# A change to a kernel

A Trainium2 kernel in raw Bass. Each change is traced through the code before it is run; then its result is given, and at the end why.

## The inputs

From the reference program:

~~~python
D_MODEL = 2048
BATCH = 1
SEQ = 512
DEPTH = 1
D_MIX = D_MODEL
NSA_HEADS = 8
NSA_KV_HEADS = 2
NSA_GROUP = NSA_HEADS // NSA_KV_HEADS
NSA_HEAD_DIM = 128
NSA_WIDTH = NSA_HEADS * NSA_HEAD_DIM
NSA_KV_WIDTH = NSA_KV_HEADS * NSA_HEAD_DIM
CMP_BLOCK = 32
CMP_STRIDE = 16
SLC_BLOCK = 64
SLC_TOP_N = 16
WINDOW = 512
SLC_QBLK = 64
WIN_QBLK = 128
RWKV_WIDTH = D_MIX - NSA_WIDTH
RWKV_HEAD_DIM = 64
RWKV_HEADS = RWKV_WIDTH // RWKV_HEAD_DIM
DECAY_LORA = 64
AAA_LORA = 64
SHIFT_COLS = 3 * RWKV_WIDTH + DECAY_LORA + AAA_LORA
NUM_BUCKETS = 32
MAX_DISTANCE = 1024
NORM_EPS = 1e-6
RWKV_GN_EPS = 64e-5
COL_Q = NSA_WIDTH
COL_KV = 6 * NSA_KV_WIDTH
COL_GATE = 3 * NSA_HEADS
COL_ZA = NSA_WIDTH
COL_ZB = RWKV_WIDTH
IN_COLS = COL_Q + COL_KV + COL_GATE + COL_ZA + SHIFT_COLS + COL_ZB
DEPTH_2 = 2
CHUNK = 64
Q_BLOCK = 128
N_MIXERS = 2
EPS = 1e-6
A_HEADS = 16
A_NOPE = 128
A_ROPE = 64
A_QK = A_NOPE + A_ROPE
A_V = 128
A_Q_LORA = 512
A_KV_LORA = 512
A_WIDTH = A_HEADS * A_V
def setup_inputs(seed=0):
    out = dict(first_inputs(seed))
    for name, value in second_inputs(seed + 1).items():
        if name != "x":
            out[name + "_2"] = value
    return out
def setup_inputs(seed=0):
    import zlib
    import numpy as np
    out = dict(_drawn_inputs(seed))
    spreads = {}
    factors = {'cmp_pos_k': 8.0,
     'rwkv_ln_b': 3.672,
     'a_norm_2': 8.0,
     'a_q_norm_2': 8.0,
     'a_kv_norm_2': 8.0,
     'a_q_gain_2': 8.0,
     'a_k_gain_2': 8.0,
     'b_norm_2': 4.89,
     'b_q_gain_2': 8.0,
     'b_k_gain_2': 8.0,
     'b_lambda_q2_2': 36.07,
     'b_lambda_k2_2': 9.693,
     'b_subln_2': 178.058,
     'b_lambda_q1_2': 2.824,
     'b_lambda_k1_2': 5.071}
    for name, (base, spread) in spreads.items():
        noise = np.random.default_rng([zlib.crc32(name.encode()), seed]).standard_normal(out[name].shape)
        drawn = base * np.exp(spread * noise) if base else spread * noise
        out[name] = __import__('jax').numpy.asarray(drawn.astype(out[name].dtype))
    for name, factor in factors.items():
        out[name] = (out[name] * factor).astype(out[name].dtype)
    return out
~~~

## The kernel

This version passes the check below. Parts that the changes do not touch are left out, as marked.

~~~python
from contextlib import ExitStack, contextmanager
import numpy as np
import concourse.bass as bass
from concourse import mybir
F32 = mybir.dt.float32
F32R = mybir.dt.float32r
I32 = mybir.dt.int32
ALU = mybir.AluOpType
ACT = mybir.ActivationFunctionType
AX = mybir.AxisListType.X
P = 128
T = 512
# ... lines 13 to 37 left out
BH = 8
# ... lines 39 to 44 left out
CONST = dict(ident=128, ones=128, bones=128, swap=128, flip=128, cen=128, eye=64, mt=256,
             lev=(1 + len(LEVELS)) * 64, cmask=2, rst=512, freq=1)
def const_cols():
    at, out = 0, {}
# ... lines 49 to 52 left out
def constants():
# ... lines 54 to 57 left out
        at, w = cols[name]
        c[:, at:at + w] = a
    put("ident", np.eye(P))
    put("ones", 1.0)
# ... lines 62 to 101 left out
        at = base
# ... lines 103 to 118 left out
def aligned(nc):
    return (nc.sbuf_base + 31) // 32 * 32
class Kernel:
    def __init__(self, nc, ctx, dram):
        self.nc, self.ctx, self.d = nc, ctx, dram
        cc, nconst = const_cols()
        at = [aligned(nc)]
        self.RES = self.sb("RES", [P, KT, T])
        at.append(aligned(nc))
        self.XH = self.sb("XH", [P, KT, T], F32R)
        at.append(aligned(nc))
        self.XL = self.sb("XL", [P, KT, T], F32R)
        self.RESR = nc.alloc_sbuf_tensor_at("RESR", [P, KT, T], F32R, offset=at[0])
        self.XHF = nc.alloc_sbuf_tensor_at("XHF", [P, KT, T], F32, offset=at[1])
        self.XLF = nc.alloc_sbuf_tensor_at("XLF", [P, KT, T], F32, offset=at[2])
        self.XHT, self.XLT = ([x[:, c, :] for c in range(KT)] for x in (self.XH, self.XL))
# ... lines 135 to 145 stand in the diff
        self.PSB = [ctx.enter_context(nc.psum_tensor(f"PS{i}", [P, T], F32)) for i in range(8)]
        self.PROJ = nc.dram_tensor("proj_scratch", [NPROJ, P, T], F32).ap()
        self.RESD = nc.dram_tensor("residual_scratch", [KT, P, T], F32).ap()
        self.MIXD = [nc.dram_tensor(f"mixed_scratch_{x}", [KT, P, T], F32).ap() for x in ("hi", "lo")]
        self.FBIAS = nc.dram_tensor("bias_scratch", [NH, T + P], F32).ap()
        self.nw = 0
        self.RAWR = [self.AR[:, j * 8 * P:(j + 1) * 8 * P] for j in range(4)]
        self.cc = cc
        self.scoped = None
        self.dump_res = False
# ... lines 156 to 166 left out
    def sb(self, name, shape, dt=F32):
        return self.ctx.enter_context(self.nc.sbuf_tensor(name, shape, dt))
    def sem(self, name):
        if self.scoped is None:
            return self.ctx.enter_context(self.nc.semaphore(name))
        self.scoped.append(self.nc.alloc_semaphore(name=name))
# ... lines 173 to 180 left out
    def c(self, name, a=0, b=None):
        at, n = self.cc[name]
# ... lines 183 to 185 left out
    def arena(self, *sizes):
        at, out = 0, []
        for n in sizes:
            out.append(self.AR[:, at:at + n])
# ... lines 190 to 194 left out
def f32(ap):
    return ap.bitcast(F32)
def param_parts(d):
# ... lines 198 to 202 left out
    for b, table in ((0, ROWS0), (1, ROWS1)):
        at = 0
        for name, n in table:
# ... lines 206 to 217 left out
            out += [(at + r, b, cc, src) for r, cc, src in parts]
            at += n
    return out
def start(k, st, res_out):
    nc, d, B, C = k.nc, k.d, k.PSB, k.c
    _, xa, tm, dg, ra, cols = k.arena(8 * T, TB * D, 4 * T, TB * P, 2 * P, 16)
    X = xa.rearrange("p (b n) -> p b n", n=D)
    TM = [tm[:, j * T:(j + 1) * T] for j in range(4)]
# ... lines 226 to 248 left out
    def low(engine, c, done):
        engine.tensor_tensor(k.XL[:, c, :], TM[c % 4], f32(k.XH[:, c, :]), ALU.subtract).then_inc(done, 1)
    with nc.Block() as block:
        @block.sync
        def _(sp):
            split = k.cc["bones"][0]
# ... lines 255 to 258 left out
            for n, (r, b, cc, src) in enumerate(parts):
                m, w = src.shape
                sp.dma_start(rows[r:r + m, b, cc:cc + w], src).then_inc(r_in if n else g_in, 16)
# ... lines 262 to 278 left out
        def _(pe):
# ... lines 280 to 290 left out
            for b in range(TB):
                pe.wait_ge(diag, b + 1)
                nc.tensor.matmul(RSB[:, b * P:(b + 1) * P], C("ones"), DG[:, b, :], start=True, stop=True).then_inc(spread, 1)
# ... lines 294 to 306 left out
        def _(act):
            A = nc.scalar.activation
            def copy(n):
# ... lines 310 to 312 left out
                A(to, frm, ACT.Copy).then_inc(a_copied, 1)
            def to_high(c):
                act.wait_ge(scaled, c + 1)
                A(k.XH[:, c, :], TM[c % 4], ACT.Copy).then_inc(high, 1)
# ... lines 317 to 335 left out
        def _(dve):
# ... lines 337 to 342 left out
            def scale(c):
# ... lines 344 to 348 left out
                V.scalar_tensor_tensor(out=TM[c % 4], in0=k.RES[:, c, :], scalar=k.prm("pre_g", c), in1=RSB[:, :], op0=ALU.mult, op1=ALU.mult).then_inc(scaled, 1)
# ... lines 350 to 375 left out
class Stream:
# ... lines 377 to 384 left out
    def add(self, w, c0, k0, nk, width=P):
        return self.pieces(nk, [(w[k0 * P:(k0 + nk) * P, c0:c0 + width], width)])
    def pieces(self, nk, parts):
        n = len(self.units)
        self.filled[n % 4] += 16 * len(parts)
        self.units.append((parts, nk, sum(width for _, width in parts), self.filled[n % 4]))
# ... lines 391 to 404 left out
        at = 0
# ... lines 406 to 408 left out
    def split_high(self, act, n):
# ... lines 410 to 414 left out
        self.nc.scalar.activation(self.shaped(self.high, n), self.shaped(self.raw, n), ACT.Copy).then_inc(self.s_high, 1)
    def split_low(self, dve, n):
# ... lines 417 to 419 left out
        self.nc.vector.tensor_tensor(self.shaped(self.low, n), self.shaped(self.raw, n), f32(self.shaped(self.high, n)), ALU.subtract).then_inc(self.s_low, 1)
# ... lines 421 to 424 left out
        mm = self.nc.tensor.matmul
# ... lines 426 to 436 left out
        mm = self.nc.tensor.matmul
# ... lines 438 to 451 left out
        mm = self.nc.tensor.matmul
# ... lines 453 to 462 left out
        mm = self.nc.tensor.matmul
# ... lines 464 to 471 left out
def layer1_tiles(st, w):
# ... lines 473 to 482 left out
    for h in range(NH):
        if h + 1 < NH:
            order.append(("query", Q0 + h + 1, (h + 1) * P))
        order.append(("za", ZA0 + h, c_za + h * P))
# ... lines 487 to 499 left out
        self.at = [0, 0, at]
# ... lines 501 to 514 left out
def nsa(k, st, tiles, ntile, res_out):
    nc, d = k.nc, k.d
    B, C = k.PSB, k.c
# ... lines 518 to 524 left out
    FB = VTF[:, 0:T + P]
# ... lines 526 to 529 left out
    PTC, TM = room.take(T), room.take(T)
# ... lines 531 to 572 left out
    with nc.Block() as block:
        @block.sync
        def _(sp):
            extra = {}
            def later(u, f):
                extra.setdefault(u, []).append(f)
# ... lines 579 to 650 left out
        def _(pe):
# ... lines 652 to 688 left out
            def turned_values(n):
# ... lines 690 to 694 left out
                src = TM if n == 4 else EV[:, n % 2, :]
# ... lines 696 to 758 left out
        def _(act):
# ... lines 760 to 765 left out
            def sigmoid(t):
# ... lines 767 to 769 left out
                if kind == "gates":
                    A(TM[0:NGATE, :], bank[0:NGATE, :], ACT.Sigmoid).then_inc(a_sig, 1)
# ... lines 772 to 780 left out
            def copy(n):
# ... lines 782 to 785 left out
                if br == 2:
                    w = wid(n)
                    A(PTC[0:w, tb * P:(tb + 1) * P], B[2 + n % 2][0:w, 0:P], ACT.Copy).then_inc(s_pt, 1)
                else:
                    A(PT[br][:, 0:tb + 1, tb * P:(tb + 1) * P], B[2 + n % 2][:, 0:(tb + 1) * P].rearrange("p (b t) -> p b t", t=P), ACT.Copy).then_inc(s_pt, 1)
            def high(h):
# ... lines 792 to 794 left out
                A(r32(HL[:, 0, :]), TM, ACT.Copy).then_inc(s_xh, 1)
            act.wait_ge(z0, 4)
            for n, name in enumerate(("pos_k", "pos_v")):
                A(KV[n][:, 2, 0:CMP], k.PRM[:, PC[name]:PC[name] + CMP], ACT.Copy).then_inc(pos_c, 1)
# ... lines 799 to 824 left out
        def _(dve):
            V = nc.vector
            TTn, STT, TS = V.tensor_tensor, V.scalar_tensor_tensor, V.tensor_scalar
            def evac(t):
# ... lines 829 to 854 left out
                else:
                    dve.wait_ge(a_sig, sigmoids.index(t) + 1)
                    if kind == "gates":
                        V.tensor_copy(TM[0:NGATE, :], TM[0:NGATE, :]).then_inc(evac_d, 1)
# ... lines 859 to 921 left out
            def output(h):
# ... lines 923 to 926 left out
                TTn(TM, B[4 + h % 2][:, :], Z[:, h % 2, :], ALU.mult).then_inc(s_out, 1)
            def low(h):
                dve.wait_ge(s_xh, h + 1)
                TTn(r32(HL[:, 1, :]), TM, HL[:, 0, :], ALU.subtract).then_inc(s_xl, 1)
# ... lines 931 to 975 left out
def rwkv(k, st, tiles, first, OU):
# ... lines 977 to 985 left out
    AR = k.STG
# ... lines 987 to 997 left out
    SQ = take(T)
    VB = SQ
# ... lines 1000 to 1009 left out
    C, B = k.c, k.PSB
# ... lines 1011 to 1059 left out
    with nc.Block() as block:
        @block.sync
        def _(sp):
# ... lines 1063 to 1084 left out
            def spill(i):
                E.wait(sp, i, "dve.xl")
                for x, buf in enumerate((SQ, Z)):
# ... lines 1088 to 1139 left out
        def _(pe):
# ... lines 1141 to 1295 left out
            def variances(i):
                E.wait(pe, i, "act.sqy")
                for b in range(TB):
                    last = mm(B[5][:, 2 * b:2 * b + 2], SQ[:, blk(b)], C("cmask"), start=True, stop=True)
# ... lines 1300 to 1389 left out
        def _(act):
# ... lines 1391 to 1423 left out
            def spread(i):
                N.wait(act, i, "dve.nrec", "pe.ss")
                N.did(A(RB.rearrange("p (b e f) -> p b e f", b=TB, e=2), wide(RQ[:, 0, :, :]), ACT.Copy), "act", "rb")
# ... lines 1427 to 1433 left out
            def token_major(i, n, x):
                N.wait(act, i, "pe.t" + x)
                S.wait(act, i - 1, "pe.y")
                N.did(A(TOK[:, n, :, :], B[6 if x in "AB" else 7][:, :].rearrange("p (c f) -> p c f", f=CH), ACT.Copy), "act", "tok" + x)
            def out_copy(i):
                S.wait(act, i, "pe.yf")
                E.wait(act, i - 1, "act.xh", "dve.xl")
                E.did(A(Y, B[5][:, :], ACT.Copy), "act", "yy")
            def out_squares(i):
                E.wait(act, i, "pe.cen")
                E.wait(act, i - 1, "pe.vt")
                if 1 <= i <= NPAIR - KEPT:
                    act.wait_ge(o_spill, 32 * i)
                E.did(A(SQ, B[7][:, :], ACT.Square), "act", "sqy")
                E.did(A(Y, B[7][:, :], ACT.Copy), "act", "yc")
# ... lines 1449 to 1451 left out
            def out_spread(i):
                E.wait(act, i, "dve.vrec", "pe.var")
                E.did(A(VB.rearrange("p (b e f) -> p b e f", b=TB, e=2), wide(RQ[:, 2, :, :]), ACT.Copy), "act", "vb")
            def high(i):
                E.wait(act, i, "dve.yz")
                if i < NPAIR - KEPT:
                    E.wait(act, i, "pe.vt")
                    x = r32(SQ)
# ... lines 1460 to 1462 left out
                E.did(A(x, Y, ACT.Copy), "act", "xh")
# ... lines 1464 to 1484 left out
            for i in range(NPAIR):
# ... lines 1486 to 1488 left out
                for l in levels:
                    for h in halves:
# ... lines 1491 to 1493 left out
                        S.did(A(X[:, HC * h:HC * h + HC, :], B[h][:, 0:HC * CH].rearrange("p (c f) -> p c f", f=CH), ACT.Copy), "act", f"xc{h}{l}")
# ... lines 1495 to 1498 left out
                    if l == 2 and tail:
                        out_squares(i - 1)
# ... lines 1501 to 1509 left out
                S.did(A(TOK[:, 0, :, :], B[7][:, :].rearrange("p (c f) -> p c f", f=CH), ACT.Copy), "act", "uvc")
# ... lines 1511 to 1514 left out
                for h in halves:
                    S.wait(act, i, f"pe.pt{h}")
                    S.wait(act, i - 1, "pe.y")
                    S.did(A(P1TA[:, HC * h:HC * h + HC, :, :], B[h][:, :].rearrange("p (c j f) -> p c j f", j=2, f=CH), ACT.Copy), "act", f"ptc{h}")
# ... lines 1519 to 1534 left out
            out_squares(i)
# ... lines 1536 to 1541 left out
        def _(dve):
# ... lines 1543 to 1546 left out
            TTn(M[:, 0, :], WA[:, 0:T], WA[:, 1:T + 1], ALU.subtract).then_inc(w_m, 1)
# ... lines 1548 to 1555 left out
            def mixed(i, n):
# ... lines 1557 to 1564 left out
                N.did(TTn(DT, IN[:, n, 0:T], IN[:, n, 1:T + 1], ALU.subtract), "dve", "d" + x)
# ... lines 1566 to 1574 left out
            def scan(i):
# ... lines 1576 to 1578 left out
                N.did(TTn(EWP, L, LW, ALU.subtract), "dve", "lp")
# ... lines 1580 to 1665 left out
            def low(i):
                E.wait(dve, i, "act.xh")
                hi, lo = (SQ, r32(Z)) if i < NPAIR - KEPT else (f32(k.XH[:, i + NPAIR, :]), k.XL[:, i + NPAIR, :])
                E.did(TTn(lo, Y, hi, ALU.subtract), "dve", "xl")
# ... lines 1670 to 1801 left out
        V = self.k.nc.vector
# ... lines 1803 to 1813 left out
        V, ANG, KF, KI = self.k.nc.vector, self.ANG, self.KF, self.KI
# ... lines 1815 to 1827 left out
        V, ANG, KF = self.k.nc.vector, self.ANG, self.KF
# ... lines 1829 to 1843 left out
def mixed_out(k, st, OU, angles):
    nc = k.nc
    Y = k.AR[:, 8 * T:24 * T].rearrange("p (c t) -> p c t", t=T)
    SQ, ACC = k.STG, k.AR[:, 30 * T:31 * T]
# ... lines 1848 to 1856 left out
    with nc.Block() as block:
# ... lines 1858 to 1865 left out
        def _(pe):
# ... lines 1867 to 1872 left out
            for j, x in enumerate((ACC, SQ[:, 1, :])):
# ... lines 1874 to 1877 left out
                for b in range(TB):
                    last = mm(SUM[:, b:b + 1], x[:, b * P:(b + 1) * P], k.c("ones", 0, 1), start=(j == 0 and b == 0), stop=(j == 1 and b == TB - 1))
# ... lines 1880 to 1882 left out
            mm(RSB[:, :], k.c("ones"), SQ[:, 0, :], start=True, stop=True)
        @block.scalar
        def _(act):
            for n in range(KT):
# ... lines 1887 to 1891 left out
                nc.scalar.activation(SQ[:, n % 2, :], Y[:, n, :], ACT.Square).then_inc(m_sq, 1)
# ... lines 1893 to 1901 left out
        def _(pool):
            for n in range(KT - 1):
                pool.wait_ge(m_sq, n + 1)
                if n == 0:
                    nc.gpsimd.tensor_copy(ACC, SQ[:, 0, :]).then_inc(m_acc, 1)
                else:
                    pool.wait_ge(m_acc, n)
                    nc.gpsimd.tensor_tensor(ACC, ACC, SQ[:, n % 2, :], ALU.add).then_inc(m_acc, 1)
        @block.vector
        def _(dve):
# ... lines 1912 to 1933 left out
            nc.vector.tensor_tensor(SQ[:, 0, :].rearrange("p (b t) -> p b t", t=P), k.c("ident").unsqueeze(1).broadcast_to([P, TB, P]), RT4.unsqueeze(2).broadcast_to([P, TB, P]), ALU.mult).then_inc(m_diag, 1)
# ... lines 1935 to 1968 left out
def latent(k, st, units, res_out):
    nc, d = k.nc, k.d
    B, C = k.PSB, k.c
# ... lines 1972 to 1983 left out
    QRG, KR, SQ, SWS = tiles(2), tiles(2), tiles(3), take(T)
# ... lines 1985 to 2001 left out
    SQO, ACC = k.STG, KPR
    NHI = [k.XHT[c] for c in range(8)] + [k.XLT[c] for c in range(8)]
    NLO = [k.ARR[:, c, :] for c in range(KT)]
    SB, TBK, OB, FB, MB = B[0:2], B[2:4], B[4], B[5:7], B[7]
    OBK = (MB, FB[0], FB[1])
# ... lines 2007 to 2023 left out
    a_evac, a_sig, a_sq, a_sum, a_mean, a_root, a_rec, a_norm, a_hi, a_lo = (k.sem("lat_" + x) for x in (
# ... lines 2025 to 2046 left out
    with nc.Block() as block:
# ... lines 2048 to 2121 left out
        def _(pe):
# ... lines 2123 to 2131 left out
            def sums(src, at, n=1):
                for tb in steps:
                    last = mm(MB[:, at + tb * n:at + (tb + 1) * n], src[:, blk(tb)], C("cmask") if n == 2 else C("ones", 0, 1), start=True, stop=True)
                return last
            def key_sums(i, e):
# ... lines 2137 to 2141 left out
                last = sums(SQ[:, e, :], e * TB)
                if e:
                    N.did(last, "pe", "kn")
            def key_factors(i, e):
# ... lines 2146 to 2148 left out
                N.did(mm(FB[e][:, :], C("ones"), SQ[:, e, :], start=True, stop=True), "pe", f"rk{e}")
# ... lines 2150 to 2161 left out
            def rotary_sums(i):
                N.wait(pe, i, "act.sqr")
                N.did(sums(SQ[:, 2, :], 4 * TB, 2), "pe", "qrs")
            def query_sums(i, e):
                N.wait(pe, i, f"act.sq{e}")
                last = sums(SQ[:, e, :], (2 + e) * TB)
# ... lines 2168 to 2200 left out
            def values(i, j):
# ... lines 2202 to 2207 left out
                for e in heads:
                    for b in range(TB):
                        last = mm(OB[:, half(e)], VT[:, b, blk(e)], PT[:, e, b, :], start=(b == 0), stop=(b == TB - 1))
# ... lines 2211 to 2225 left out
            def first_tiles():
# ... lines 2227 to 2230 left out
                def stat(c):
                    pe.wait_ge(h_sq, c + 1)
                    mm(MB[:, :], C("ones"), GT[:, c % 2, :], start=(c == 0), stop=(c == KT - 1)).then_inc(h_stat, 1)
# ... lines 2234 to 2241 left out
            def mean_square(c):
                pe.wait_ge(a_sq, c + 1)
                mm(SB[c // 4][:, :], C("ones"), SQ[:, c % 3, :], start=(c % 4 == 0), stop=(c % 4 == 3)).then_inc(a_sum, 1)
            def rotary_key():
                pe.wait_ge(kp_q, 1)
                for tb in steps:
                    last = mm(MB[:, tb:tb + 1], SQ[:, 2, blk(tb)], C("cmask", 0, 1), start=True, stop=True)
# ... lines 2249 to 2319 left out
        def _(act):
            A = nc.scalar.activation
            def key_square(i, e):
                N.wait(act, i, f"dve.ck{e}")
                N.wait(act, i - 1, "pe.qns")
                N.did(A(SQ[:, e, :], KN[i % 2][:, e, :], ACT.Square), "act", f"sk{e}")
            def rotary_square(i):
                N.wait(act, i, "dve.qg")
                N.wait(act, i - 1, "pe.qrs")
                N.did(A(SQ[:, 2, :], FB[0][:, :], ACT.Square), "act", "sqr")
            def query_square(i, e):
                N.wait(act, i, f"dve.cq{e}", f"pe.rk{e}")
                N.did(A(SQ[:, e, :], QN[i % 2][:, e, :], ACT.Square), "act", f"sq{e}")
# ... lines 2333 to 2336 left out
            def value_copy(i, j):
                V_.wait(act, i, "pe." + "ab"[j])
                O.wait(act, i - 1, "pe.v1")
                V_.did(A(VT[:, 2 * j:2 * j + 2, :], FB[j][:, :].rearrange("p (b n) -> p b n", b=2), ACT.Copy), "act", "ab"[j])
# ... lines 2341 to 2346 left out
            def copy(i, u):
# ... lines 2348 to 2351 left out
                for e in heads:
                    R.wait(act, i, f"pe.t{u}{e}")
                    R.did(A(PT[:, e, :, blk(u % 2)], TBK[e][:, :].rearrange("p (b t) -> p b t", t=P), ACT.Copy), "act", f"c{u}{e}")
            def high(i):
# ... lines 2356 to 2364 left out
                O.did(A(x, Z[i % 2], ACT.Copy), "act", "hi")
            def square(c):
# ... lines 2367 to 2369 left out
                A(SQ[:, c % 3, :], RAW[:, c, :], ACT.Square).then_inc(a_sq, 1)
# ... lines 2371 to 2379 left out
            def split_ahead(x):
                for c in range(4 * x, 4 * x + 4):
                    act.wait_ge(a_norm, c + 1)
                    A(CH_[c], RAW[:, c, :], ACT.Copy).then_inc(a_hi, 1)
            def rotary_key_square():
                act.wait_ge(a_evac, KPE_TILE + 1)
                act.wait_ge(a_sum, 8)
                A(SQ[:, 2, :], KPR, ACT.Square).then_inc(kp_q, 1)
            def square_and_high(n):
                act.wait_ge(h_add, n + 1)
                A(k.XHT[n], k.RES[:, n, :], ACT.Copy, scale=k.prm("a_norm", n)).then_inc(h_hi, 1)
# ... lines 2391 to 2455 left out
            for n in range(KT):
# ... lines 2457 to 2463 left out
                A(NHI[n], RT[n % 6], ACT.Copy, scale=k.prm("b_norm", n)).then_inc(o_hi, 1)
# ... lines 2465 to 2474 left out
        def _(dve):
# ... lines 2476 to 2487 left out
            def key_means(i):
                N.wait(dve, i, "pe.kn")
                kpc = KPC.unsqueeze(1).broadcast_to([P, 2, TB])
                do("meank", STT(out=RM[:, 0:2 * TB].rearrange("p (e b) -> p e b", e=2), in0=MB[:, 0:2 * TB].rearrange("p (e b) -> p e b", e=2), scalar=1.0 / QK, in1=kpc, op0=ALU.mult, op1=ALU.add))
            def key_diagonals(i):
# ... lines 2493 to 2495 left out
                for e in heads:
                    r = RS[:, e * TB:(e + 1) * TB].unsqueeze(2).broadcast_to([P, TB, P])
                    do(f"dg{e}", TTn(SQ[:, e, :].rearrange("p (b t) -> p b t", t=P), C("ident").unsqueeze(1).broadcast_to([P, TB, P]), r, ALU.mult))
# ... lines 2499 to 2515 left out
            def query_factors(i):
                N.wait(dve, i, "pe.qns")
                do("meanr", TS(RM[:, 4 * TB:6 * TB], MB[:, 4 * TB:6 * TB], 1.0 / QK, EPS, ALU.mult, ALU.add))
                N.wait(dve, i, "dve.meanr")
                do("meanq", STT(out=RM[:, 2 * TB:4 * TB].rearrange("p (e b) -> p e b", e=2), in0=MB[:, 2 * TB:4 * TB].rearrange("p (e b) -> p e b", e=2), scalar=1.0 / QK, in1=RM[:, 4 * TB:6 * TB].rearrange("p (b e) -> p e b", e=2), op0=ALU.mult, op1=ALU.add))
# ... lines 2521 to 2546 left out
            def output(i, j):
# ... lines 2548 to 2551 left out
                O.did(TTn(z, OB[:, :].rearrange("p (e q) -> p e q", e=2), z, ALU.mult), "dve", f"o{j}")
            def low(i):
                O.wait(dve, i, "act.hi")
                x = slice(slot(i), slot(i) + 2)
                if spilled(i):
                    O.did(TTn(r32(Z[i % 2]), Z[i % 2], HI, ALU.subtract), "dve", "lo")
                elif i < 4:
                    O.did(TTn(k.XL[:, x, :], Z[i % 2], f32(k.XH[:, x, :]), ALU.subtract), "dve", "lo")
                else:
                    O.did(TTn(k.RESR[:, 8 + slot(i):10 + slot(i), :], Z[i % 2], f32(k.RESR[:, x, :]), ALU.subtract), "dve", "lo")
# ... lines 2562 to 2565 left out
            def out_low(n):
                dve.wait_ge(o_hi, n + 1)
                STT(out=NLO[n], in0=RT[n % 6], scalar=k.prm("b_norm", n), in1=f32(NHI[n]), op0=ALU.mult, op1=ALU.subtract).then_inc(o_lo, 1)
# ... lines 2569 to 2579 left out
            def residual(n):
                STT(out=Y[:, n, :], in0=Y[:, n, :], scalar=k.prm("post_g", n), in1=OB[:, :], op0=ALU.mult, op1=ALU.mult).then_inc(h_y, 1)
# ... lines 2582 to 2584 left out
            def residual_low(n):
                dve.wait_ge(h_hi, n + 1)
                STT(out=k.XLT[n], in0=k.RES[:, n, :], scalar=k.prm("a_norm", n), in1=f32(k.XHT[n]), op0=ALU.mult, op1=ALU.subtract).then_inc(h_lo, 1)
            def row_norm():
                dve.wait_ge(h_stat, KT)
                TS(RSA, MB[:, :], 1.0 / D, EPS, ALU.mult, ALU.add).then_inc(h_mean, 1)
# ... lines 2591 to 2601 left out
            def split_behind(x):
                for c in range(4 * x, 4 * x + 4):
                    dve.wait_ge(a_hi, c + 1)
                    TTn(CL[c], RAW[:, c, :], f32(CH_[c]), ALU.subtract).then_inc(a_lo, 1)
# ... lines 2606 to 2608 left out
            def rotary_key():
                dve.wait_ge(kp_m, 2)
                TS(KPC, MB[:, 0:TB], 1.0 / QK, EPS, ALU.mult, ALU.add).then_inc(kp_c, 1)
# ... lines 2612 to 2705 left out
def diff_units(st, w, w_out):
    U0 = len(st.units)
    for h in range(BH):
# ... lines 2709 to 2719 left out
def layer3(k, st, units, carry):
    nc, d = k.nc, k.d
    B, C = k.PSB, k.c
    HALF = range(2)
    NS = 2 * TB
    XH, XL, ACC = carry
    U0, OU = units
    NPU = 16 * BH
# ... lines 2728 to 2730 left out
    o.append(0)
# ... lines 2732 to 2738 left out
    QNH, QNL, KNH, KNL = ([k.RESR[:, 4 + 2 * n + c, :] for c in HALF] for n in range(4))
    OUTS = tiles(8, 3)
    S_ = take(4 * T, 3).rearrange("p (j c t) -> p j c t", c=2, t=T)
    TM = k.EXT[:, 0:2, :]
    DM, PT = tiles(TB), tiles(TB)
    PTH, PTL = k.XH[:, 12:16, :], k.EXTR[:, 2:6, :]
    Z = [tiles(2, 1) for _ in HALF]
    def values_of(x):
        return x.rearrange("p (b n) -> p b n", b=2)
# ... lines 2748 to 2753 stand in the diff
    PQF, CQF = take(TB, 2), take(TB, 2)
    PQI, CQI = take(TB, 2).bitcast(I32), take(TB, 2).bitcast(I32)
    RC = take(TB, 2)
    SG = k.STG
    PI, CI = PT[:, 0, :].bitcast(I32), PT[:, 1, :].bitcast(I32)
    PF, CF, ANG = PT[:, 2, :], PT[:, 3, :], TM[:, 0, :]
    RT = [QF[:, 0, :], QF[:, 1, :], KF[:, 0, :], KF[:, 1, :]]
    OT = [OUTS[:, 0, :], OUTS[:, 1, :]]
    OC = [OUTS[:, 2 + j, :].rearrange("p (b c) -> p b c", c=P) for j in HALF]
    FB, SB, TBK, OB, MB = B[0:2], B[2:4], B[4], B[5:7], B[7]
    OUB = [*FB, *OB, MB]
# ... lines 2765 to 2768 left out
    p_scores, p_turned, p_values, p_osq, p_qsum, p_ksum, p_rk, p_v, p_lam, p_ot = (s("d_pe_" + x) for x in (
        "scores", "turned", "values", "out_sums", "q_sums", "k_sums", "key_factors", "v_tokens", "lambda", "out_turned"))
    v_bias, v_max, v_nmax, v_rec, v_pa, v_prob, v_evac, v_rqr, v_rqx, v_dg, v_key, v_osr, v_o, v_oz, v_lo, v_lam, v_gate, v_rs = (s("d_dve_" + x) for x in (
        "biased", "max", "scaled_max", "recips", "first", "probs", "evacuated", "q_recip", "q_factor", "diag", "keys", "out_recip", "out", "out_gated", "out_low", "lambda", "gated", "norm"))
    a_kroot, a_exp, a_pt, a_sq, a_root, a_rs, a_sig, a_os, a_oroot, a_hi, a_lam, a_oc = (s("d_act_" + x) for x in (
        "key_roots", "exps", "pt", "squares", "roots", "norm", "sigmoid", "out_squares", "out_root", "out_high", "lambda", "out_copied"))
# ... lines 2775 to 2780 stand in the diff
    def blk(b):
        return slice(b * P, (b + 1) * P)
    def slope(h):
        return float(2.0 ** -((h + 1) * 8.0 / BH))
    def nth(a, u):
        return a * TB + u
    def ob(b):
        return OB if b + 1 < BH else SB
# ... lines 2789 to 2791 left out
    with nc.Block() as block:
        @block.sync
        def _(sp):
# ... lines 2795 to 2798 left out
            def spill(b):
                sp.wait_ge(v_lo, 2 * b + 2)
                for x in HALF:
                    sp.dma_start(OUTD[x][2 * b:2 * b + 2, :, :].rearrange("c p t -> p c t"), HL[:, 2 * x:2 * x + 2, :]).then_inc(o_spill, 16)
            for p in range(BH):
# ... lines 2804 to 2807 left out
            sp.wait_ge(o_spill, 32 * (BH - 2))
# ... lines 2809 to 2820 left out
            sp.wait_ge(v_klo, 2 * BH)
# ... lines 2822 to 2832 left out
            for j in HALF:
                sp.wait_ge(o_done[j], 16 * (KT // 2))
        @block.tensor
        def _(pe):
            mm = nc.tensor.matmul
            def tile(p, i):
# ... lines 2839 to 2841 left out
                for h in HALF if t else (1,):
                    st.matmuls(pe, U0 + 2 * t + h, FB[t % 2], XH, XL, 8 * h, h == 0, h == 1)
            def scores(a, u):
# ... lines 2845 to 2847 left out
                for c in HALF:
# ... lines 2849 to 2860 left out
            def values(b):
                pe.wait_ge(v_ptl, TB * b + TB)
                pe.wait_ge(v_evac, evacs(b, 5))
                if b + 1 < BH:
                    pe.wait_ge(v_key, 2 * b + 4)
                else:
                    pe.wait_ge(v_bias, NS * BH)
                for j in HALF:
# ... lines 2869 to 2871 left out
                        mm(out, vh, PTH[:, x, :], start=(x == 0), stop=False)
                        mm(out, vh, PTL[:, x, :], start=False, stop=False)
                        last = mm(out, vl, PTH[:, x, :], start=False, stop=(x == TB - 1))
                    last.then_inc(p_values, 1)
            def out_sums(b):
                if b + 1 < BH:
                    pe.wait_ge(a_root, b + 2)
# ... lines 2879 to 2886 stand in the diff
                    last = mm(MB[:, :], C("ones"), TM[:, j, :], start=(j == 0), stop=(j == 1))
                last.then_inc(p_osq, 1)
            def sums(p, n, x0, done):
                pe.wait_ge(a_sq, 4 * p + 2 * n + 2)
                if n == 0 and p >= 2:
                    pe.wait_ge(a_oroot, p - 1)
                elif n == 0 and p:
                    pe.wait_ge(a_root, p)
                for c in HALF:
                    for b in range(TB):
                        at = n * NS + c * TB + b
                        last = mm(MB[:, at:at + 1], SQ[:, c, blk(b)], C("ones", 0, 1), start=True, stop=True)
                last.then_inc(done, 1)
            def key_factors(p):
# ... lines 2901 to 2908 stand in the diff
                        pe.wait_ge(v_evac, evacs(p, 2 + c))
                    last = st.tokens(pe, U0 + 16 * p + 8 + u, FB[c], (2 * c, 2 * c + 1), XH, XL, 4 * u, u == 0, u == 3)
                    if u == 3:
                        last.then_inc(p_v, 1)
                if u < 3:
                    last.then_inc(st.s_used, 1)
            def row_norm():
                mm(OB[0][:, :], C("ones"), ACC, start=True, stop=True).then_inc(p_rs, 1)
                for b in range(TB):
                    last = mm(OB[1][:, b:b + 1], ACC[:, blk(b)], C("ones", 0, 1), start=True, stop=True)
                last.then_inc(p_rs, 1)
            def out_unit(n, h, part=None):
                if h == 0 and part != 1:
# ... lines 2922 to 2924 left out
                    elif n < 4:
                        pe.wait_ge(v_o, 2 * (BH - 1))
                    elif n == 4:
                        pe.wait_ge(a_oroot, BH)
# ... lines 2929 to 2932 left out
                if h == 1 and n == 0:
                    pe.wait_ge(x_back[2], 32)
                    pe.wait_ge(v_lo, 2 * BH)
# ... lines 2936 to 2944 left out
            for p in range(BH):
# ... lines 2946 to 2949 left out
                if p == 0:
                    pe.wait_ge(v_lam, 3)
                    mm(MB[:, 0:2], C("ones"), LM[:, 0:2], start=True, stop=True).then_inc(p_lam, 1)
# ... lines 2953 to 2981 left out
            a, b = BH - 1, BH - 2
# ... lines 2983 to 3000 left out
                out_unit(n, 0)
            for n in range(KT):
                if n >= NFIRST:
                    out_unit(n, 0)
                out_unit(n, 1)
                if n:
                    out_turned(n - 1)
# ... lines 3008 to 3016 stand in the diff
            def exps(a, u):
                g = nth(a, u)
                for c in HALF:
                    j = 2 * (g % 3) + c
                    act.wait_ge(v_nmax, g + 1)
                    x = S_[:, g % 2, c, :]
                    Ac(x, x, ACT.Exp, scale=slope(a), bias=MX[:, 6 + j:7 + j], accum_out=MX[:, 12 + j:13 + j]).then_inc(a_exp, 1)
            def copy(a, u):
# ... lines 3025 to 3029 left out
                Ac(PTH[:, :, blk(u)], TBK[:, :].rearrange("p (b t) -> p b t", t=P), ACT.Copy).then_inc(a_pt, 1)
            def square(p, i):
                c = i % 2
                act.wait_ge(v_evac, evacs(p, i))
                if i < 2:
                    if p:
                        act.wait_ge(v_key, 2 * (p - 1) + c + 1)
# ... lines 3037 to 3042 stand in the diff
                for c in HALF:
                    act.wait_ge(v_evac, evacs(p, c))
                    Ac(QNH[c], QF[:, c, :], ACT.Copy).then_inc(a_qhi, 1)
            def key_high(p):
                if p:
                    act.wait_ge(p_scores, NS * p)
                for c in HALF:
                    act.wait_ge(v_key, 2 * p + c + 1)
                    Ac(KNH[c], KF[:, c, :], ACT.Copy).then_inc(a_khi, 1)
            def root(p):
# ... lines 3053 to 3055 left out
                Ac(RQM[:, 0:NS], MB[:, 0:NS], ACT.Sqrt, scale=1.0 / HD, bias=LM[:, 6:7]).then_inc(a_root, 1)
                for c in HALF:
                    act.wait_ge(p_rk, 2 * p + c + 1)
                    Ac(SQ[:, c, :], OB[c][:, :], ACT.Sqrt, scale=1.0 / HD, bias=LM[:, 6:7]).then_inc(a_kroot, 1)
            def sigmoid(p, j):
                act.wait_ge(v_evac, evacs(p, 6 + j))
                if p:
                    act.wait_ge(v_gate, 2 * p + j - 1)
                Ac(SG[:, j, :], Z[p % 2][:, j, :], ACT.Sigmoid).then_inc(a_sig, 1)
            def out_squares(b):
                for j in HALF:
                    act.wait_ge(p_values, 2 * b + j + 1)
                    if b:
                        act.wait_ge(v_lo, 2 * b)
                    Ac(TM[:, j, :], ob(b)[j][:, :], ACT.Square).then_inc(a_os, 1)
            def out_root(b):
                act.wait_ge(p_osq, b + 1)
                Ac(RS, MB[:, :], ACT.Sqrt, scale=1.0 / (2 * HD), bias=LM[:, 6:7]).then_inc(a_oroot, 1)
            def high(b):
                for j in HALF:
                    act.wait_ge(v_oz, 2 * b + j + 1)
                    if b >= BH - 2:
# ... lines 3078 to 3083 left out
                    Ac(x, TM[:, j, :], ACT.Copy).then_inc(a_hi, 1)
            def out_copy(n):
# ... lines 3086 to 3088 left out
                Ac(OC[n % 2], TBK[:, :].rearrange("p (b c) -> p b c", c=P), ACT.Copy).then_inc(a_oc, 1)
            act.wait_ge(v_rs, 2)
            Ac(RS, RB, ACT.Sqrt).then_inc(a_rs, 1)
            Ac(RC, RC, ACT.Sqrt).then_inc(a_rs, 1)
            for p in range(BH):
# ... lines 3094 to 3102 left out
                if p == 0:
                    act.wait_ge(p_lam, 1)
                    Ac(LM[:, 2:4], MB[:, 0:2], ACT.Exp).then_inc(a_lam, 1)
                if b >= 0:
                    out_squares(b)
# ... lines 3108 to 3116 left out
                if b >= 0:
                    out_root(b)
                st.split_high(act, m + 7)
                if a >= 0:
                    copy(a, 1)
                st.split_high(act, m + 8)
                if a >= 0:
# ... lines 3124 to 3129 stand in the diff
                    high(b)
                if a >= 0:
                    copy(a, 2)
                st.split_high(act, m + 11)
                st.split_high(act, m + 12)
                root(p)
                if a >= 0:
# ... lines 3137 to 3145 left out
            a, b = BH - 1, BH - 2
            sigmoid(a, 1)
            exps(a, 0)
            out_squares(b)
# ... lines 3150 to 3160 left out
            out_squares(a)
# ... lines 3162 to 3168 left out
            for n in range(KT):
                if n and n < NFIRST - 1:
                    st.split_high(act, m + NFIRST + 5 + n)
                elif n >= NFIRST - 1:
                    for u in HALF:
# ... lines 3174 to 3176 left out
        def _(dve):
            V = nc.vector
            TTn, STT, TS = V.tensor_tensor, V.scalar_tensor_tensor, V.tensor_scalar
            for j in HALF:
# ... lines 3181 to 3183 left out
            def lam():
                dve.wait_ge(a_lam, 1)
                TTn(LM[:, 4:5], LM[:, 3:4], LM[:, 2:3], ALU.subtract).then_inc(v_lam, 1)
# ... lines 3187 to 3189 left out
            def distances():
# ... lines 3191 to 3202 left out
                for tb in range(TB):
                    do(TS(DM[:, tb, :], PF, PQF[:, tb:tb + 1], None, ALU.subtract))
# ... lines 3205 to 3208 left out
            def row_norm():
                dve.wait_ge(p_rs, 2)
                TS(RB, OB[0][:, :], 1.0 / D, EPS, ALU.mult, ALU.add).then_inc(v_rs, 1)
                TS(RC, OB[1][:, 0:TB], 1.0 / D, EPS, ALU.mult, ALU.add).then_inc(v_rs, 1)
# ... lines 3213 to 3216 left out
            def evac(p, i):
                c = i % 2
                if i in (4, 5):
# ... lines 3220 to 3223 left out
                    for j in HALF:
                        b = 2 * c + j
                        TS(high[:, j, :], FB[c][:, 2 * P * j:2 * P * j + 2 * P], RC[:, b:b + 1], None, ALU.mult).then_inc(v_vhi, 1)
                    for j in HALF:
                        b = 2 * c + j
                        dve.wait_ge(v_vhi, 4 * p + b + 1)
                        last = STT(out=low[:, j, :], in0=FB[c][:, 2 * P * j:2 * P * j + 2 * P], scalar=RC[:, b:b + 1], in1=f32(high[:, j, :]), op0=ALU.mult, op1=ALU.subtract)
# ... lines 3231 to 3240 left out
            def gate(p, c):
                dve.wait_ge(a_sig, 2 * p + c + 1)
                z = Z[p % 2][:, c, :]
                TTn(z, z, SG[:, c, :], ALU.mult).then_inc(v_gate, 1)
            def bias(a, u):
# ... lines 3246 to 3250 left out
                for c in HALF:
                    dve.wait_ge(p_scores, 2 * g + c + 1)
                    STT(out=S_[:, g % 2, c, :], in0=SB[c][:, :], scalar=RQ[a % 2][:, c * TB + u:c * TB + u + 1], in1=DM[:, u, :], op0=ALU.mult, op1=ALU.subtract).then_inc(v_bias, 1)
                j = 2 * (g % 3)
                for c in HALF:
# ... lines 3256 to 3276 left out
            def key_recip(p, c):
                dve.wait_ge(a_kroot, 2 * p + c + 1)
                V.reciprocal(SQ[:, c, :], SQ[:, c, :]).then_inc(v_dg, 1)
            def keys(p):
                for c in HALF:
                    dve.wait_ge(v_dg, 2 * p + c + 1)
                    x = KF[:, c, :]
                    STT(out=x, in0=x, scalar=LM[:, 7:8], in1=SQ[:, c, :], op0=ALU.mult, op1=ALU.mult).then_inc(v_key, 1)
            def query_low(p):
                for c in HALF:
                    dve.wait_ge(a_qhi, 2 * p + c + 1)
                    TTn(QNL[c], QF[:, c, :], f32(QNH[c]), ALU.subtract).then_inc(v_qlo, 1)
            def key_low(p):
                for c in HALF:
                    dve.wait_ge(a_khi, 2 * p + c + 1)
                    TTn(KNL[c], KF[:, c, :], f32(KNH[c]), ALU.subtract).then_inc(v_klo, 1)
            def probs_low(a, u):
                dve.wait_ge(a_pt, nth(a, u) + 1)
                TTn(PTL[:, :, blk(u)], TBK[:, :].rearrange("p (b t) -> p b t", t=P), f32(PTH[:, :, blk(u)]), ALU.subtract).then_inc(v_ptl, 1)
            def output(b):
# ... lines 3297 to 3299 left out
                dve.wait_ge(v_gate, 2 * b + 2)
                for j in HALF:
                    STT(out=TM[:, j, :], in0=ob(b)[j][:, :], scalar=k.prm("subln", j), in1=RS, op0=ALU.mult, op1=ALU.mult).then_inc(v_o, 1)
                for j in HALF:
                    dve.wait_ge(v_o, 2 * b + j + 1)
                    STT(out=TM[:, j, :], in0=TM[:, j, :], scalar=1.0 - LAM_INIT, in1=Z[b % 2][:, j, :], op0=ALU.mult, op1=ALU.mult).then_inc(v_oz, 1)
            def low(b):
                for j in HALF:
                    dve.wait_ge(a_hi, 2 * b + j + 1)
                    if b >= BH - 2:
                        TTn(XL[2 * b + j], TM[:, j, :], f32(XH[2 * b + j]), ALU.subtract).then_inc(v_lo, 1)
                    else:
                        TTn(r32(HL[:, 2 + j, :]), TM[:, j, :], HL[:, j, :], ALU.subtract).then_inc(v_lo, 1)
            def out_evac(n):
                st.used(dve, OU[n, 1])
                dve.wait_ge(rt_in[n % 4], 16 * (n // 4) + 16)
                if n >= 2:
                    dve.wait_ge(p_ot, n - 1)
                TTn(OT[n % 2], OUB[n % NFIRST][:, :], RT[n % 4], ALU.add).then_inc(v_evac, 1)
            row_norm()
            for p in range(BH):
                a, b, m = p - 1, p - 2, U0 + 16 * p + 3
                st.split_low(dve, m)
                if p:
                    evac(p - 1, 7)
                    gate(p - 1, 0)
                if b >= 0:
                    probs_low(b, 3)
                if p:
# ... lines 3329 to 3382 left out
            a, b = BH - 1, BH - 2
# ... lines 3384 to 3458 left out
~~~

## The check

Each version is built for the chip and then run in the instruction-level simulator with its race detector on. The run must end, and the outputs must be finite and agree with the reference within bounds. A version can fail by a data race, a semaphore race, a deadlock, NaN or inf, wrong values, a read of memory that it has not written, or a refusal by the build. The simulator fills memory that was never written with NaN and refuses most reads of bytes that still belong to an earlier tile.

## Change 1, to the kernel above

~~~diff
--- before.py
+++ after.py
@@ -135,11 +135,15 @@
         at.append(aligned(nc))
         self.C = self.sb("C", [P, nconst])
         self.CR = nc.alloc_sbuf_tensor_at("CR", [P, 3, T], F32R, offset=at[3] + 4 * cc["bones"][0])
+        self.ONESR = nc.alloc_sbuf_tensor_at("ONESR", [P, P], F32R, offset=at[3] + 4 * cc["ones"][0])
         self.PRM = self.sb("PRM", [P, 2 * P])
+        at.append(aligned(nc))
         self.STG = self.sb("STG", [P, 2, T])
+        self.STGR = nc.alloc_sbuf_tensor_at("STGR", [P, 2, T], F32R, offset=at[4])
         at = aligned(nc)
         self.AR = self.sb("AR", [P, ARENA])
         self.ARR = nc.alloc_sbuf_tensor_at("ARR", [P, KT, T], F32R, offset=at + 4 * 8 * T)
+        self.SQR = nc.alloc_sbuf_tensor_at("SQR", [P, 2, T], F32R, offset=at + 4 * 24 * T)
         at = aligned(nc)
         self.EXT = self.sb("EXT", [P, EXTRA, T])
         self.EXTR = nc.alloc_sbuf_tensor_at("EXTR", [P, EXTRA, T], F32R, offset=at)
@@ -2748,6 +2752,7 @@
     VTH = [[values_of(k.XL[:, 12 + 2 * j + c, :]) for c in HALF] for j in HALF]
     VTL = [[values_of(x) for x in pair] for pair in ((k.CR[:, 0, :], k.CR[:, 1, :]), (k.CR[:, 2, :], k.EXTR[:, 6, :]))]
     SQ, HL = tiles(2, 2), tiles(4, 2)
+    SQH, SQL, TMH, TML = k.STGR, k.SQR, k.EXTR[:, 1, :], k.EXTR[:, 0, :]
     RB, RS = ACC, k.AR[:, 31 * T:32 * T]
     o[2], ends[2] = 32 * T, ARENA
     RQM, RQ, MX, LM = take(16, 2), [take(8, 2), take(8, 2)], take(36, 2), take(8, 2)
@@ -2775,6 +2780,7 @@
     o_spill, x_back, rt_in = s("d_out_spilled"), [s(f"d_x_back{j}") for j in range(3)], [s(f"d_res_in{j}") for j in range(4)]
     o_done = [s(f"d_out_stored{j}") for j in HALF]
     p_rs, g_os = s("d_pe_norm"), s("d_pool_out_squares")
+    a_sqhi, g_sqlo, g_ohi, g_olo = s("d_act_squares_high"), s("d_pool_squares_low"), s("d_pool_out_squares_high"), s("d_pool_out_squares_low")
     a_qhi, a_khi, v_qlo, v_klo, v_ptl, v_vhi = (s("d_" + x) for x in ("q_high", "k_high", "q_low", "k_low", "probs_low", "values_high"))
     for p in range(BH):
         st.by[U0 + 16 * p + 11] = lambda eng, p=p: eng.wait_ge(p_v, 2 * p + 2)
@@ -2879,8 +2885,9 @@
                 else:
                     pe.wait_ge(a_oroot, b)
                 if b < BH - 2:
-                    pe.wait_ge(g_os, b + 1)
-                    mm(MB[:, :], C("ones"), TM[:, 0, :], start=True, stop=True).then_inc(p_osq, 1)
+                    pe.wait_ge(g_olo, b + 1)
+                    mm(MB[:, :], k.ONESR[:, :], TMH, start=True, stop=False)
+                    mm(MB[:, :], k.ONESR[:, :], TML, start=False, stop=True).then_inc(p_osq, 1)
                     return
                 pe.wait_ge(a_os, 2 * b + 2)
                 for j in HALF:
@@ -2901,8 +2908,9 @@
                 if p >= 2:
                     pe.wait_ge(v_o, 2 * (p - 1))
                 for c in HALF:
-                    pe.wait_ge(a_sq, 4 * p + 2 + c + 1)
-                    mm(OB[c][:, :], C("ones"), SQ[:, c, :], start=True, stop=True).then_inc(p_rk, 1)
+                    pe.wait_ge(g_sqlo, 2 * p + c + 1)
+                    mm(OB[c][:, :], k.ONESR[:, :], SQH[:, c, :], start=True, stop=False)
+                    mm(OB[c][:, :], k.ONESR[:, :], SQL[:, c, :], start=False, stop=True).then_inc(p_rk, 1)
             def value_unit(p, u):
                 for c in HALF:
                     if u == 0:
@@ -3008,9 +3016,20 @@
             out_turned(KT - 1)
         @block.gpsimd
         def _(pool):
-            for b in range(BH - 2):
+            Pt = nc.gpsimd.tensor_tensor
+            def out_squares(b):
                 pool.wait_ge(a_os, 2 * b + 2)
-                nc.gpsimd.tensor_tensor(TM[:, 0, :], TM[:, 0, :], TM[:, 1, :], ALU.add).then_inc(g_os, 1)
+                Pt(TM[:, 0, :], TM[:, 0, :], TM[:, 1, :], ALU.add).then_inc(g_os, 1)
+                pool.wait_ge(g_os, b + 1)
+                nc.gpsimd.tensor_copy(TMH, TM[:, 0, :]).then_inc(g_ohi, 1)
+                pool.wait_ge(g_ohi, b + 1)
+                Pt(TML, TM[:, 0, :], f32(TMH), ALU.subtract).then_inc(g_olo, 1)
+            for p in range(BH):
+                if p >= 2:
+                    out_squares(p - 2)
+                for c in HALF:
+                    pool.wait_ge(a_sqhi, 2 * p + c + 1)
+                    Pt(SQL[:, c, :], SQ[:, c, :], f32(SQH[:, c, :]), ALU.subtract).then_inc(g_sqlo, 1)
         @block.scalar
         def _(act):
             Ac = nc.scalar.activation
@@ -3037,6 +3056,11 @@
                 else:
                     act.wait_ge(p_qsum, p + 1)
                 Ac(SQ[:, c, :], (QF, KF)[i // 2][:, c, :], ACT.Square).then_inc(a_sq, 1)
+            def square_high(p, c):
+                act.wait_ge(a_sq, 4 * p + 2 + c + 1)
+                if p:
+                    act.wait_ge(v_gate, 2 * p)
+                Ac(SQH[:, c, :], SQ[:, c, :], ACT.Copy).then_inc(a_sqhi, 1)
             def query_high(p):
                 if p:
                     act.wait_ge(p_scores, NS * p)
@@ -3124,6 +3148,8 @@
                     exps(a, 2)
                 for i in (2, 3):
                     square(p, i)
+                for c in HALF:
+                    square_high(p, c)
                 st.split_high(act, m + 9)
                 st.split_high(act, m + 10)
                 if b >= 0:
~~~

### Trace

**Step 1, hunks in order.**
- Allocation: adds `ONESR` over C's ones columns, `STGR` over `STG`, and `SQR` over AR columns 24T to 26T. `at` gains index 4.
- layer3 names: `SQH=STGR`, `SQL=SQR`, `TMH=EXTR[:,1]`, `TML=EXTR[:,0]`.
- Semaphores: `a_sqhi`, `g_sqlo`, `g_ohi`, `g_olo`.
- PE `out_sums`: for b<6, two F32R matmuls into MB, waiting on `g_olo`.
- PE `key_factors`: two F32R matmuls into `OB[c]`, waiting on `g_sqlo`.
- Pool: `out_squares` gains a high/low split, and a loop over p adds the low part of the key squares.
- Act: `square_high(p, c)` is defined and called after squares 2 and 3.

**Step 2, offsets.** Does `at[4]` name STG? `at` holds RES, XH, XL, then C at index 3 (the existing CR uses `at[3]`). The new append follows PRM and directly precedes `self.sb("STG")`, so index 4 is STG. ONESR starts at column 128 of C and is 128 wide. CR starts at bones, column 256, so the layer3 value tiles stored in CR leave the ones intact. 1.0 is exact in a rounded format. These are aliases, so no space is added.

**Step 3, which bytes is SQL?** SQR lies at AR 24T. Region 2 takes `tiles(2, 2)` for SQ and `tiles(4, 2)` for HL, six tiles. RB is ACC (AR 30T in the output stage), RS is 31T, and region 2 then resumes at 32T. Six tiles ending at 30T start at 24T, so SQ is 24T to 26T and HL is 26T to 30T. The region's start line is left out, but the numbers fit. SQL is therefore SQ in place, and `Pt(SQL, SQ, SQH)` reads each element where it writes it. No neighbour is overwritten.

**Step 4, TM in place.** TM is `EXT[:, 0:2]`, so TMH is TM1 and TML is TM0. For b=0, Pool waits for `a_os` 2, adds TM1 into TM0 (`g_os` 1), waits for that, and copies TM0 over TM1 (`g_ohi` 1). It then waits and subtracts into TM0 (`g_olo` 1). TM1's squares were consumed by the add, which completes before the copy. Each pair is separated by a semaphore wait, which the Trainium skill's GPSIMD reference asks for only across cores. For b=5 the counts are `a_os` 12 and `g_olo` 6. PE reads both halves, and the second matmul raises `p_osq`. DVE's `output` writes TM after using RS, made by `out_root` behind `p_osq` b+1. Some of its own wait lines are hidden, but RS was already a needed input. The tail, b=6 and 7, keeps the fp32 path on `a_os`, and Pool does not touch those squares.

**Step 5, key squares, p=0.** Act writes SQ0 and SQ1 (`a_sq` 3 and 4). `square_high(0,0)` waits for `a_sq` 3 and `square_high(0,1)` for 4. Pool waits for `a_sqhi` 1, subtracts in SQ0, and raises `g_sqlo` 1; c=1 gives 2. PE waits for 1, then 2. At p=7, `a_sq` is 31 and 32, and `a_sqhi` and `g_sqlo` are 15 and 16. Each semaphore has one incrementing engine.

**Step 6, does another reader want the full SQ?** `sums(p, n, ...)` reads SQ, and n=1 would read the key squares while Pool rewrites them. For n=0 the reader is closed: the key `square` waits for `p_qsum` p+1 before replacing the query squares. A call with n=1 would lie in omitted lines. `root` reads only `MB[:, 0:NS]`, while n=1 would write from NS upward, and the key factor comes from the ones product in `key_factors`. No printed line consumes a key sum, so no printed access conflicts. This stays an unseen point.

**Step 7, SQ after the product.** `root` waits for `p_rk` 2p+c+1 before the square root replaces `SQ[:, c]`. `p_rk` is raised by the second matmul, and the PE page states that matmuls complete in program order, so both halves are read. Pool's subtraction precedes that through `g_sqlo`. DVE's reciprocal waits for `a_kroot`. The next query square waits for `v_key`.

**Step 8, STG shared with SG.** For p=3, `square_high` waits for `v_gate` 6. The gates of p=0,1,2 give exactly 6, so `gate(2,1)` has read SG. For p=0 no gate has used SG. In the other direction, `sigmoid(p,0)` needs evac 6, which follows the value tiles. The visible Act order puts `root(p)` after `split_high` m+12, and the sigmoid call is hidden, presumably after it. Once `root` has waited for both `p_rk` counts, PE and Pool are done with SQH. `sigmoid(p,1)` falls in the next trip, as the tail call `sigmoid(a, 1)` after the loop shows, so it is later still. A sigmoid before `root` would conflict, but no printed line places it there.

**Step 9, cycles.** Does `v_gate` 2p close a loop? It needs `gate(p-1,1)`, hence `sigmoid(p-1,1)`, which the tail pattern puts at the head of trip p. That is before `square_high` on Act. On DVE, `gate(p-1,0)` is at the trip's start. The other gate's line is omitted; it would block if placed after `key_recip(p)`. Pool's trip p first needs `a_os` 2(p-2)+2. Act issues `out_squares(b)` before squares 2 and 3, so Pool's prerequisite comes earlier on Act too. PE's `out_sums(b)` needs only Pool's first part of that trip. No printed cycle appears.

**Step 10, legality and PSUM.** Pool touches SBUF only. Both matmul operands are F32R. SQH is written by an Act copy with F32R output, while TMH, TML and SQL are written by Pool through F32R views. ONESR is the exception: its bytes arrive under C as plain fp32. The Trainium skill does not say whether a builder objects; the values are exact. Each product is 128 by 512 fp32, one 2 KiB bank. `start=True` clears the bank and the immediately following `start=False` adds. The `a_oroot`, `a_root` and `v_o` bank waits before them stay.

**Step 11, accuracy.** High plus low rounded parts times exact ones retain nearly all the fp32 square, so the norms should change negligibly.

**Step 12, weighing.** No printed fault was found. The riskiest access is the F32R high square in STG, shared with the sigmoid tile. It is closed before the write by `act.wait_ge(v_gate, 2 * p)` and afterwards by `root`'s wait on `p_rk`. What remains is the hidden placement of `gate(p-1,1)`, `sigmoid(p,0)` and any key sum, plus ONESR's acceptance. The forecast is that the version passes.

Verdict before the run: it passes the check (chance of passing: 77 in 100).

### Result

The version read memory that it had not written, or went out of bounds.

~~~text
RuntimeError: Attempt to read data for sbuf tensor ONESR_53 (id: 14) accessed memory that's potentially conflicting with
  - C (line 172, 
~~~

## Trying a fix

The message, cut after "(line 172,", refuses a read through ONESR_53 (id: 14) of bytes that belong to C. The change lays `self.ONESR` over the ones columns, 128 to 256, of C. Nothing writes through `ONESR`; the bytes were filled under C, yet `key_factors` and `out_sums` read them through the alias. The other aliases are written through their own names before the matmuls read them: SQH by Act, SQL, TMH and TML by Pool. A repair has to give `ONESR` its own rounded writer without taking the bytes that `C("ones")` still reads. A copy in place would only turn the refusal round. Columns 1792 to 1920, directly after CR's three tiles, likely hold only part of `rst`, which layer3 likely no longer reads, so no space is added. PE must wait for the copy.

~~~diff
--- before.py
+++ after.py
@@ -136,5 +136,5 @@
         self.C = self.sb("C", [P, nconst])
         self.CR = nc.alloc_sbuf_tensor_at("CR", [P, 3, T], F32R, offset=at[3] + 4 * cc["bones"][0])
-        self.ONESR = nc.alloc_sbuf_tensor_at("ONESR", [P, P], F32R, offset=at[3] + 4 * cc["ones"][0])
+        self.ONESR = nc.alloc_sbuf_tensor_at("ONESR", [P, P], F32R, offset=at[3] + 4 * (cc["bones"][0] + 3 * T))
         self.PRM = self.sb("PRM", [P, 2 * P])
         at.append(aligned(nc))
@@ -2780,5 +2780,5 @@
     o_spill, x_back, rt_in = s("d_out_spilled"), [s(f"d_x_back{j}") for j in range(3)], [s(f"d_res_in{j}") for j in range(4)]
     o_done = [s(f"d_out_stored{j}") for j in HALF]
-    p_rs, g_os = s("d_pe_norm"), s("d_pool_out_squares")
+    p_rs, g_os, g_ones = s("d_pe_norm"), s("d_pool_out_squares"), s("d_pool_ones")
     a_sqhi, g_sqlo, g_ohi, g_olo = s("d_act_squares_high"), s("d_pool_squares_low"), s("d_pool_out_squares_high"), s("d_pool_out_squares_low")
     a_qhi, a_khi, v_qlo, v_klo, v_ptl, v_vhi = (s("d_" + x) for x in ("q_high", "k_high", "q_low", "k_low", "probs_low", "values_high"))
@@ -2909,4 +2909,5 @@
                     pe.wait_ge(v_o, 2 * (p - 1))
                 for c in HALF:
+                    pe.wait_ge(g_ones, 1)
                     pe.wait_ge(g_sqlo, 2 * p + c + 1)
                     mm(OB[c][:, :], k.ONESR[:, :], SQH[:, c, :], start=True, stop=False)
@@ -3018,4 +3019,5 @@
         def _(pool):
             Pt = nc.gpsimd.tensor_tensor
+            nc.gpsimd.tensor_copy(k.ONESR[:, :], C("ones")).then_inc(g_ones, 1)
             def out_squares(b):
                 pool.wait_ge(a_os, 2 * b + 2)
~~~

`ONESR` is now written as F32R through its own name, and `g_ones` orders that write before the first `key_factors`, which on PE precedes every `out_sums`. `C("ones")` stays under C. The new risks are the hidden length of `LEVELS`, since fewer than four levels would let the tile reach `freq`, and a hidden late read of `rst`. A hidden key sum over SQ may also show only now. A pass is somewhat more likely than not. Chance of passing: 66 in 100.

The patched version passed the check.

The run confirms that a writer under the alias's own name ends the refusal; the patched version was not run on a chip. The patch mainly quiets the check: PE reads the same 1.0 values as before, at other bytes. It gives up columns 1792 to 1920 of `C` and adds a copy; only the first of the sixteen `g_ones` waits can matter. The place after CR, and `key_factors` preceding every `out_sums` on PE, rested on left-out lines.

## Why change 1 failed

The deciding rule comes from the check and its message, not from a skill page: for most reads, a matmul operand's here included, bytes filled under one tensor's name may not be read as another's until something has written them under that other name. Before the change the ones were filled and read as `C`, through `C("ones")`, so the two names never differed.

On a chip (not run) no fault is expected from this read: the address holds 1.0 as four-byte words, `C("ones")` already feeds a matmul in the earlier `row_norm`, and `ONESR` names exactly those 128 columns.

The trace in hindsight. Step 10 held the fact and asked the wrong question. It noted that the bytes of `ONESR` "arrive under C as plain fp32", then treated the matter as dtype acceptance and let "the values are exact" close it, though the check states that most reads of bytes still belonging to an earlier tile are refused. Step 2 likewise checked only address and value: "1.0 is exact in a rounded format."

No step asked who writes under the name `ONESR`. The printed diff answers it: the name occurs once as an allocation and four times as a matmul operand, never as an output. `SQH`, `SQL`, `TMH` and `TML` each appear as an output before a matmul reads them, and that contrast would have shown the fault.

Step 12 did list "ONESR's acceptance" among what remained, but it named the `STG` share as the riskiest access; the alias without a writer was riskier. Its statement "No printed fault was found" missed this one, and the forecast of a pass was wrong. The semaphore values recounted in steps 4, 5 and 8 hold.

To carry over. When a change adds an aliasing tensor through `alloc_sbuf_tensor_at`, find an instruction that writes those bytes under the new name before the first read through it. Correct addresses and values under the old name do not satisfy this simulator.
